# Routing-weight build moved from GpSimd to ScalarE, the last weight group staged in separate DRAM tensors with an early first load, and more expert blocks computed ahead

A Trainium2 kernel in Tile, reviewed for correctness before it was run.

## The reference

~~~python
import jax, jax.numpy as jnp
from jax import lax
import numpy as np
D_MODEL = 1024
BATCH = 1
SEQ = 1024
DEPTH = 1
CHUNK = 64
Q_BLOCK = 128
SB_WIDTH = D_MODEL // 2
SB_HEAD_DIM = 64
SB_HEADS = SB_WIDTH // SB_HEAD_DIM
ML_WIDTH = D_MODEL - SB_WIDTH
ML_HEADS = 4
ML_HEAD_DIM = ML_WIDTH // ML_HEADS
MIX_WIDTH = SB_WIDTH + ML_WIDTH
CONV_WIDTH = 4
IN_SIZES = (SB_WIDTH, SB_WIDTH, SB_WIDTH, 2 * ML_WIDTH, ML_WIDTH, ML_WIDTH, ML_HEADS, ML_HEADS)
IN_WIDTH = 3 * SB_WIDTH + 4 * ML_WIDTH + 2 * ML_HEADS
PEER_HEADS = 8
PEER_NKEYS = 128
PEER_EXPERTS = PEER_NKEYS * PEER_NKEYS
PEER_TOPK = 16
PEER_QDIM = 256
PEER_HALF = PEER_QDIM // 2
PEER_TOKEN_BLOCK = 128
N_MOD = 6
EPS = 1e-6
kernel_name = "hybrid_stickbreak_mlstm_peer_adaln"
def rms_norm(x, g):
    x32 = x.astype(jnp.float32)
    y = x32 * lax.rsqrt(jnp.mean(x32 * x32, axis=-1, keepdims=True) + EPS)
    return (y * g.astype(jnp.float32)).astype(x.dtype)
def causal_depthwise_conv(x, w):
    return lax.conv_general_dilated(
        x, w[:, None, :].astype(x.dtype), window_strides=(1,),
        padding=[(CONV_WIDTH - 1, 0)], dimension_numbers=('NWC', 'WIO', 'NWC'),
        feature_group_count=x.shape[-1])
def stick_breaking(q, k, v):
    s_len, d = q.shape[2], q.shape[-1]
    scale = d ** -0.5
    outs = []
    for t0 in range(0, s_len, Q_BLOCK):
        t1 = t0 + Q_BLOCK
        z = jnp.einsum('bhtd,bhsd->bhts', q[:, :, t0:t1], k[:, :, :t1]).astype(jnp.float32) * scale
        visible = jnp.arange(t1)[None, :] < jnp.arange(t0, t1)[:, None]
        log_keep = jnp.where(visible, jax.nn.log_sigmoid(-z), 0.0)
        log_between = lax.cumsum(log_keep, axis=3, reverse=True) - log_keep
        w = jnp.where(visible, jnp.exp(jax.nn.log_sigmoid(z) + log_between), 0.0)
        outs.append(jnp.einsum('bhts,bhsd->bhtd', w, v[:, :, :t1].astype(jnp.float32)))
    return jnp.concatenate(outs, axis=2).astype(v.dtype)
def mlstm(q, k, v, i_pre, f_pre):
    b, nh, s_len, d = q.shape
    nc = s_len // CHUNK
    f32 = jnp.float32
    def to_chunks(t):
        t = t.reshape((b, nh, nc, CHUNK) + t.shape[3:])
        return jnp.moveaxis(t, 2, 0)
    qc = to_chunks(q.astype(f32))
    kc = to_chunks(k.astype(f32) * (d ** -0.5))
    vc = to_chunks(v.astype(f32))
    a = jnp.cumsum(to_chunks(jax.nn.log_sigmoid(f_pre.astype(f32))), axis=-1)
    li = to_chunks(i_pre.astype(f32))
    causal = jnp.tril(jnp.ones((CHUNK, CHUNK), dtype=bool))
    def step(carry, inp):
        c_state, n_state, m_state = carry
        q_c, k_c, v_c, a_c, i_c = inp
        log_d = jnp.where(causal, a_c[..., :, None] - a_c[..., None, :] + i_c[..., None, :], -jnp.inf)
        log_inter = a_c + m_state[..., None]
        m_row = jnp.maximum(jnp.max(log_d, axis=-1), log_inter)
        w_intra = jnp.exp(log_d - m_row[..., None])
        w_inter = jnp.exp(log_inter - m_row)
        s_qk = jnp.einsum('bhtk,bhsk->bhts', q_c, k_c) * w_intra
        num = (jnp.einsum('bhts,bhsv->bhtv', s_qk, v_c)
               + w_inter[..., None] * jnp.einsum('bhvk,bhtk->bhtv', c_state, q_c))
        den = jnp.sum(s_qk, axis=-1) + w_inter * jnp.einsum('bhk,bhtk->bht', n_state, q_c)
        h = num / jnp.maximum(jnp.abs(den), jnp.exp(-m_row))[..., None]
        a_end = a_c[..., -1]
        log_w = a_end[..., None] - a_c + i_c
        m_new = jnp.maximum(a_end + m_state, jnp.max(log_w, axis=-1))
        w_s = jnp.exp(log_w - m_new[..., None])
        decay = jnp.exp(a_end + m_state - m_new)
        c_new = decay[..., None, None] * c_state + jnp.einsum('bhs,bhsv,bhsk->bhvk', w_s, v_c, k_c)
        n_new = decay[..., None] * n_state + jnp.einsum('bhs,bhsk->bhk', w_s, k_c)
        return (c_new, n_new, m_new), h
    init = (jnp.zeros((b, nh, d, d), f32), jnp.zeros((b, nh, d), f32), jnp.zeros((b, nh), f32))
    _, h = lax.scan(step, init, (qc, kc, vc, a, li))
    h = jnp.moveaxis(h, 0, 2).reshape(b, nh, s_len, d)
    return h.astype(v.dtype)
def peer(h, w_q, sub_keys, expert_u, expert_v):
    b, s_len, d = h.shape
    q = jnp.einsum('bsd,dq->bsq', h, w_q).reshape(b, s_len, PEER_HEADS, 2, PEER_HALF)
    scores = jnp.einsum('bshpc,hpnc->bshpn', q, sub_keys).astype(jnp.float32)
    top_s, top_i = lax.top_k(scores, PEER_TOPK)
    cand_s = (top_s[..., 0, :, None] + top_s[..., 1, None, :]).reshape(b, s_len, PEER_HEADS, PEER_TOPK * PEER_TOPK)
    cand_i = (top_i[..., 0, :, None] * PEER_NKEYS + top_i[..., 1, None, :]).reshape(b, s_len, PEER_HEADS, PEER_TOPK * PEER_TOPK)
    best_s, best_pos = lax.top_k(cand_s, PEER_TOPK)
    best_i = jnp.take_along_axis(cand_i, best_pos, axis=-1)
    gate = jax.nn.softmax(best_s, axis=-1)
    n_sel = PEER_HEADS * PEER_TOPK
    nb = (b * s_len) // PEER_TOKEN_BLOCK
    xs = h.reshape(nb, PEER_TOKEN_BLOCK, d)
    idx = best_i.reshape(nb, PEER_TOKEN_BLOCK, n_sel)
    gs = gate.reshape(nb, PEER_TOKEN_BLOCK, n_sel)
    def token_block(args):
        xb, ib, gb = args
        u = jnp.take(expert_u, ib, axis=0)
        act = jax.nn.gelu(jnp.einsum('td,tkd->tk', xb, u).astype(jnp.float32), approximate=False)
        vv = jnp.take(expert_v, ib, axis=0)
        return jnp.einsum('tk,tkd->td', (gb * act).astype(h.dtype), vv)
    y = lax.map(token_block, (xs, idx, gs))
    return y.reshape(b, s_len, d)
def setup_inputs(seed: int = 0) -> dict:
    key = jax.random.key(seed)
    ks = jax.random.split(key, 20)
    nrm = jax.random.normal
    D = D_MODEL
    return {
        "x": nrm(ks[0], (BATCH, SEQ, D), jnp.float32),
        "c": nrm(ks[1], (BATCH, D), jnp.float32),
        "w_ada": nrm(ks[2], (DEPTH, D, N_MOD * D), jnp.float32) * (0.5 * D ** -0.5),
        "b_ada": nrm(ks[3], (DEPTH, N_MOD * D), jnp.float32) * 0.02,
        "g_norm1": 1.0 + 0.02 * nrm(ks[4], (DEPTH, D), jnp.float32),
        "w_in": nrm(ks[5], (DEPTH, D, IN_WIDTH), jnp.float32) * D ** -0.5,
        "b_igate": 0.1 * nrm(ks[6], (DEPTH, ML_HEADS), jnp.float32),
        "b_fgate": 3.0 + 3.0 * jax.random.uniform(ks[7], (DEPTH, ML_HEADS), jnp.float32),
        "conv_w": nrm(ks[8], (DEPTH, CONV_WIDTH, 2 * ML_WIDTH), jnp.float32) * CONV_WIDTH ** -0.5,
        "g_q_sb": 1.0 + 0.02 * nrm(ks[9], (DEPTH, SB_HEAD_DIM), jnp.float32),
        "g_k_sb": 1.0 + 0.02 * nrm(ks[10], (DEPTH, SB_HEAD_DIM), jnp.float32),
        "g_out_sb": 1.0 + 0.02 * nrm(ks[11], (DEPTH, SB_HEADS, SB_HEAD_DIM), jnp.float32),
        "g_out_ml": 1.0 + 0.02 * nrm(ks[12], (DEPTH, ML_HEADS, ML_HEAD_DIM), jnp.float32),
        "w_out": nrm(ks[13], (DEPTH, MIX_WIDTH, D), jnp.float32) * MIX_WIDTH ** -0.5,
        "g_norm2": 1.0 + 0.02 * nrm(ks[14], (DEPTH, D), jnp.float32),
        "w_q_peer": nrm(ks[15], (DEPTH, D, PEER_HEADS * PEER_QDIM), jnp.float32) * D ** -0.5,
        "sub_keys": nrm(ks[16], (DEPTH, PEER_HEADS, 2, PEER_NKEYS, PEER_HALF), jnp.float32) * PEER_HALF ** -0.5,
        "expert_u": nrm(ks[17], (DEPTH, PEER_EXPERTS, D), jnp.float32) * D ** -0.5,
        "expert_v": nrm(ks[18], (DEPTH, PEER_EXPERTS, D), jnp.float32),
    }
def reference(x, c, w_ada, b_ada, g_norm1, w_in, b_igate, b_fgate, conv_w, g_q_sb, g_k_sb,
              g_out_sb, g_out_ml, w_out, g_norm2, w_q_peer, sub_keys, expert_u, expert_v):
    b, s_len, _ = x.shape
    cuts = []
    acc = 0
    for size in IN_SIZES[:-1]:
        acc += size
        cuts.append(acc)
    def to_heads(t, n):
        return t.reshape(b, s_len, n, -1).transpose(0, 2, 1, 3)
    for l in range(DEPTH):
        mod = jnp.einsum('bd,dm->bm', jax.nn.silu(c), w_ada[l]) + b_ada[l]
        shift1, scale1, gate1, shift2, scale2, gate2 = jnp.split(mod[:, None, :], N_MOD, axis=-1)
        h = rms_norm(x, g_norm1[l]) * (1 + scale1) + shift1
        proj = jnp.einsum('bsd,dn->bsn', h, w_in[l])
        q_sb, k_sb, v_sb, qk_ml, v_ml, o_ml, i_ml, f_ml = jnp.split(proj, cuts, axis=-1)
        q_sb = rms_norm(to_heads(q_sb, SB_HEADS), g_q_sb[l])
        k_sb = rms_norm(to_heads(k_sb, SB_HEADS), g_k_sb[l])
        y_sb = stick_breaking(q_sb, k_sb, to_heads(v_sb, SB_HEADS)).transpose(0, 2, 1, 3)
        y_sb = rms_norm(y_sb, g_out_sb[l])
        qk_ml = jax.nn.silu(causal_depthwise_conv(qk_ml, conv_w[l]))
        q_ml, k_ml = jnp.split(qk_ml, 2, axis=-1)
        i_pre = (i_ml + b_igate[l]).transpose(0, 2, 1)
        f_pre = (f_ml + b_fgate[l]).transpose(0, 2, 1)
        y_ml = mlstm(to_heads(q_ml, ML_HEADS), to_heads(k_ml, ML_HEADS), to_heads(v_ml, ML_HEADS), i_pre, f_pre)
        y_ml = rms_norm(y_ml.transpose(0, 2, 1, 3), g_out_ml[l]) * jax.nn.sigmoid(o_ml).reshape(b, s_len, ML_HEADS, ML_HEAD_DIM)
        mixed = jnp.concatenate([y_sb.reshape(b, s_len, SB_WIDTH), y_ml.reshape(b, s_len, ML_WIDTH)], axis=-1)
        x = x + gate1 * jnp.einsum('bsm,md->bsd', mixed, w_out[l])
        h2 = rms_norm(x, g_norm2[l]) * (1 + scale2) + shift2
        x = x + gate2 * peer(h2, w_q_peer[l], sub_keys[l], expert_u[l], expert_v[l])
    return x
_drawn_inputs = setup_inputs
def setup_inputs(seed=0):
    import zlib
    import numpy as np
    out = dict(_drawn_inputs(seed))
    spreads = {}
    factors = {'g_norm1': 4.454,
     'b_igate': 200.0,
     'g_q_sb': 7.626,
     'g_k_sb': 7.393,
     'g_out_sb': 50.415,
     'g_out_ml': 81.545,
     'g_norm2': 15.128}
    for name, (base, spread) in spreads.items():
        noise = np.random.default_rng([zlib.crc32(name.encode()), seed]).standard_normal(out[name].shape)
        drawn = base * np.exp(spread * noise) if base else spread * noise
        out[name] = __import__('jax').numpy.asarray(drawn.astype(out[name].dtype))
    for name, factor in factors.items():
        out[name] = (out[name] * factor).astype(out[name].dtype)
    return out
~~~

## The kernel before

This version passed the check below.

Parts that the change does not touch are left out, as marked.

~~~python
from contextlib import ExitStack
from itertools import islice
import concourse.bass as bass
import concourse.tile as tile
from concourse import mybir
from concourse.masks import make_identity
F32 = mybir.dt.float32
F32R = mybir.dt.float32r
BF16 = mybir.dt.bfloat16
I32 = mybir.dt.int32
U32 = mybir.dt.uint32
AF = mybir.ActivationFunctionType
ALU = mybir.AluOpType
AX = mybir.AxisListType
P = 128
S = 1024
D = 1024
KB = D // P
H = 512
NT = S // P
ND = 640
G = S - ND
NH = G // P
HALF = G % P
ND0 = ND - H
GROUPS = [(0, 512), (512, 256), (768, 256)]
GRP = [(0, ND - 256), (ND - 256, 256)]
NR = 256
TB = 32
NG = ND // TB
BB = 4
Y_BY = 2000
G_STEP = 1.0
CUT = (28, 20, 24, 24)
X_BY = 500
W_T = ((0,), (1, 2))
ACT_HOT = 5 * [(3, 7)]
NB = 128
GB = 3
GU = 4
DG = 3
N_A = (6, 6)
AHEAD = [3, 4, 5, 6, 7, 9, 11, 13, 15, 17, 19, 21]
SC_TAG = ("mm", "mm", "z")
EPS = 1e-6
NEG = -1e30
KST = 5
REST = (0, 11, 0, 11, 0, 11)
NSEL = 128
CNT = [16, 8, 5, 4, 3, 2, 2, 2] + [1] * 8
START = [sum(CNT[:r]) for r in range(17)]
NCAND = START[16]
def woven(*parts):
    live = [[g, 0, n] for g, n in parts if n]
    while live:
        x = min(live, key=lambda x: x[1] / x[2])
        step = next(x[0], live)
        if step is live:
            live.remove(x)
# ... lines 60 to 70 left out
def urgent(tc, g, by):
    end = object()
    while True:
        with tc.high_priority(by):
            step = next(g, end)
        if step is end:
            return
        yield step
def run(g):
    for _ in g:
        pass
class Kernel:
    def __init__(self, ctx, tc, a, outs, dbg=None):
        self.ctx, self.tc, self.nc, self.a, self.outs, self.dbg = ctx, tc, tc.nc, a, outs, dbg
    def split(self, src, hi, lo, hi_eng="s", lo_eng="v"):
# ... lines 86 to 88 left out
        else:
            nc.vector.tensor_copy(hi, src)
        e = nc.vector if lo_eng == "v" else nc.gpsimd
        e.tensor_sub(lo, src, hi.bitcast(F32))
    def mm3(self, out, sh, sl, mh, ml, start, stop, skip=False):
        mm = self.nc.tensor.matmul
        mm(out, sh, mh, start=start, stop=False, skip_group_check=skip)
        mm(out, sh, ml, start=False, stop=False, skip_group_check=skip)
        mm(out, sl, mh, start=False, stop=stop, skip_group_check=skip)
    def mm(self, out, st, mv, start, stop, skip=False):
        if len(st) == 2:
            self.mm3(out, *st, *mv, start, stop, skip)
        else:
            self.nc.tensor.matmul(out, st[0], mv[0], start=start, stop=stop, skip_group_check=skip)
    def dump(self, name, ap, sl=None):
        if self.dbg and name in self.dbg:
            dst = self.dbg[name]
            self.nc.sync.dma_start(dst if sl is None else dst[sl], ap)
    def consts(self):
        nc, a = self.nc, self.a
        c = self.ctx.enter_context(self.tc.tile_pool(name="const", bufs=1))
        e = self.cp = self.early_c.enter_context(self.tc.tile_pool(name="early", bufs=1, side="right", reuse_waits="tile"))
        self.ident = c.tile([P, P], F32, name="ident")
        make_identity(nc, self.ident)
        ones = self.ones = e.tile([P, P], F32, name="ones")
        nc.gpsimd.memset(ones, 1.0)
        self.ones_r = e.tile([P, P], F32R, name="ones_r")
        nc.vector.tensor_copy(self.ones_r, ones)
        tmp = e.tile([P, P], F32, name="tmpc")
        nc.gpsimd.affine_select(out=tmp, in_=ones, pattern=[[-1, P]], base=0, channel_multiplier=1,
                                compare_op=ALU.is_ge, fill=0.0)
        self.tri_r = e.tile([P, P], F32R, name="tri_r")
        nc.vector.tensor_copy(self.tri_r, tmp)
        self.cot_r = e.tile([P, P], F32R, name="cot_r")
        nc.vector.tensor_sub(self.cot_r, ones, tmp)
        zeros = self.zeros = tmp
        nc.gpsimd.memset(zeros, 0.0)
        self.neg_strict = e.tile([P, P], F32, name="neg_strict")
        nc.gpsimd.affine_select(out=self.neg_strict, in_=zeros, pattern=[[1, P]], base=-1, channel_multiplier=-1,
                                compare_op=ALU.is_ge, fill=NEG)
        self.neg_causal = e.tile([P, P], F32, name="neg_causal")
        nc.gpsimd.affine_select(out=self.neg_causal, in_=zeros, pattern=[[1, P]], base=0, channel_multiplier=-1,
                                compare_op=ALU.is_ge, fill=NEG)
        self.mean64 = e.tile([P, P], F32, name="mean64")
        nc.gpsimd.memset(self.mean64, 0.0)
        nc.gpsimd.memset(self.mean64[0:64, 0:64], 1.0 / 64)
        nc.gpsimd.memset(self.mean64[64:128, 64:128], 1.0 / 64)
        self.mean128 = e.tile([P, P], F32, name="mean128")
        nc.gpsimd.memset(self.mean128, 1.0 / 128)
        self.eps = c.tile([P, 1], F32, name="eps")
        nc.gpsimd.memset(self.eps, EPS)
        small = {}
        for n, shape in (("g1c", [P, KB]), ("g2c", [P, KB]), ("b_ada_c", [P, 48]), ("gq", [P, 1]), ("gk", [P, 1]),
                         ("gsb", [P, 4]), ("gml", [P, 4]), ("convT", [P, KB, 4]), ("bif", [P, 1])):
            t = c.tile(shape, F32, name=n)
# ... lines 144 to 147 left out
        self.starts = e.tile([P, 16], F32, name="starts")
        for r in range(16):
            nc.gpsimd.memset(self.starts[:, r : r + 1], float(START[r]))
        self.iota = c.tile([P, P], F32, name="iota")
        nc.gpsimd.iota(self.iota, pattern=[[1, P]], base=0, channel_multiplier=0, allow_small_or_imprecise_dtypes=True)
        self.rows = e.tile([P, 2, 16, 16], BF16, name="rows")
        nc.vector.tensor_copy(self.rows[:, 0], self.starts.unsqueeze(2).to_broadcast([P, 16, 16]))
        nc.vector.tensor_copy(self.rows[:, 1], self.iota[:, 0:16].unsqueeze(2).to_broadcast([P, 16, 16]))
        self.iota_b = c.tile([P, P, 4], BF16, name="iota_b")
        nc.vector.tensor_copy(self.iota_b, self.iota.unsqueeze(2).to_broadcast([P, P, 4]))
        self.mean1024 = e.tile([P, P], F32, name="mean1024")
        nc.gpsimd.memset(self.mean1024, 1.0 / D)
        self.mod = c.tile([P, 48], F32, name="mod")
        self.mod_q = c.tile([P, 2, 48], F32, name="mod_q")
        self.scol = e.tile([P, KB], F32, name="scol")
        self.scol2 = c.tile([P, KB], F32, name="scol2")
    def mod_part(self, pool, lo, hi):
        nc, a = self.nc, self.a
        n = D // 2
        for m in range(lo, hi):
            for q in range(2):
                qs = slice(q * n, (q + 1) * n)
                w = pool.tile([P, n], F32, tag="kst", name=f"wada{m}_{q}", bufs=KST)
                nc.sync.dma_start(w, a["w_adaT"][m][:, qs])
                nc.vector.scalar_tensor_tensor(out=w, in0=w, scalar=1.0, in1=self.sc_row[:, qs], op0=ALU.mult,
                                               op1=ALU.mult, accum_out=self.mod_q[:, q, m : m + 1])
            yield
        for q in range(2):
            nc.vector.tensor_add(self.mod[:, lo:hi], (self.mod if q else self.b_ada_c)[:, lo:hi],
                                 self.mod_q[:, q, lo:hi])
    def mod_rest(self, pool):
        nc = self.nc
        yield from self.mod_part(pool, 16, 48)
        nc.vector.scalar_tensor_tensor(out=self.scol2, in0=self.mod[:, 32:40], scalar=1.0, in1=self.g2c, op0=ALU.add,
                                       op1=ALU.mult)
        nc.sync.dma_start(self.g2_d.rearrange("(i p) -> p i", p=P), self.mod[:, 40:48])
    def sigmoid(self, out, x, t, mul=False):
        nc = self.nc
        nc.scalar.activation(t, x, AF.Abs)
        nc.scalar.activation(t, t, AF.Exp, scale=-1.0)
        nc.scalar.activation(t, t, AF.Ln, bias=1.0)
        nc.vector.scalar_tensor_tensor(out=t, in0=x, scalar=0.0, in1=t, op0=ALU.min, op1=ALU.subtract)
# ... lines 190 to 194 left out
    def rsqrt_wide(self, ms, tag, n=H, pool=None, width=H):
        nc, w = self.nc, pool or self.wk
        y = w.tile([P, width], F32, tag="rw_y", name=f"rwy{tag}", bufs=2)[:, :n]
        nc.scalar.activation(y, ms, AF.Ln, bias=self.eps[:, 0:1])
        nc.scalar.activation(y, y, AF.Exp, scale=-0.5)
        t = w.tile([P, width], F32, tag="rw_t", name=f"rwt{tag}", bufs=1)[:, :n]
# ... lines 201 to 205 left out
    def weights(self, src, name, pool=None):
        w = pool or self.wp
        wh = w.tile([P, KB, 128], F32R, tag="wh", name=f"wh{name}", bufs=2)
        wl = w.tile([P, KB, 128], F32R, tag="wl", name=f"wl{name}", bufs=2)
        n, e = (4, "v") if w is self.wp else (2, "g")
        for q in range(KB // n):
            ks = slice(n * q, n * q + n)
            wf = w.tile([P, n, 128], F32, tag="wf", name=f"wf{name}_{q}", bufs=3)
# ... lines 214 to 216 left out
    def start(self, hp, st):
        nc, a, pp = self.nc, self.a, self.pp
        xs = st.tile([P, KB, S], F32, tag="xs", name="xs")
        self.hh = hp.tile([P, KB, S], F32R, tag="hh", name="hh")
        self.hl = hp.tile([P, KB, S], F32R, tag="hl", name="hl")
        for f in range(2):
            fs = slice(f * H, f * H + H)
            ms = pp.tile([P, H], F32, tag="z", name=f"msx{f}")
            for k in range(KB):
                nc.sync.dma_start(xs[:, k, fs], a["xT"][:, k, fs])
                sq = st.tile([P, H], F32, tag="sq", name=f"sqx{f}_{k}", bufs=3)
# ... lines 228 to 230 left out
            for k in range(KB):
                if not f:
                    for m in (k, 8 + k):
                        w = st.tile([P, D], F32, tag="ada", name=f"wada{m}", bufs=4)
# ... lines 235 to 245 left out
                u = st.tile([P, H], F32, tag="u", name=f"u{f}_{k}", bufs=3)
# ... lines 247 to 254 left out
    def feat(self, nb, name, pool=None, tag="mm"):
        wh, wl = self.weights(self.a["w_in"][nb], name, pool)
        for f in range(2):
            fs = slice(f * H, f * H + H)
            ps = self.pp.tile([P, H], F32, tag=tag, name=f"ip{name}_{f}")
# ... lines 260 to 262 left out
    def parts(self, tag, name):
        w = self.wk
        return [w.tile([P, H], F32R, tag=tag + x, name=f"{tag}{x}{name}", bufs=2) for x in "hl"]
# ... lines 266 to 273 left out
    def proj_sb(self, p):
        nc, w, pp = self.nc, self.wk, self.pp
        kv = []
        for isk in (1, 0):
            qk = self.parts("qk"[isk], f"s{p}")
            for f, ps in self.feat(isk * 4 + p, f"{'qk'[isk]}{p}", tag="mm" if p else "Cy"[isk]):
                nm = f"{'qk'[isk]}{p}_{f}"
                sq = w.tile([P, H], F32, tag="sq", name=f"sq{nm}", bufs=1)
                nc.scalar.activation(sq, ps, AF.Square)
                q = w.tile([P, H], F32, tag="kst", name=f"n{nm}", bufs=KST)
                nc.scalar.copy(q, ps)
                ms = pp.tile([P, H], F32, tag="mm" if p else "z", name=f"ms{nm}")
# ... lines 286 to 295 left out
    def proj_v(self, nb, name, v, dst):
        nc, w = self.nc, self.wk
        for f, ps in self.feat(nb, name):
            t = w.tile([P, H], F32, tag="kst", name=f"{name}_{f}", bufs=KST)
            nc.scalar.copy(t, ps)
            tp = self.pp.tile([P, H], F32, tag="mm", name=f"t{name}_{f}")
# ... lines 302 to 304 left out
            t = w.tile([P, H], F32, tag="kst", name=f"d{name}_{f}", bufs=KST)
# ... lines 306 to 310 left out
    def proj_ml(self, h):
        nc, w = self.nc, self.wk
        kv = []
        for isk in (1, 0):
# ... lines 315 to 318 left out
            for f, ps in self.feat(12 + b, f"c{b}"):
                fs = slice(f * H, f * H + H)
                cr = w.tile([P, H + 3], F32, tag="cr", name=f"craw{b}_{f}", bufs=2)
# ... lines 322 to 327 left out
                ca = w.tile([P, H], F32, tag="kst", name=f"cacc{b}_{f}", bufs=KST)
# ... lines 329 to 332 left out
                t = w.tile([P, H], F32, tag="kst", name=f"csig{b}_{f}", bufs=KST)
# ... lines 334 to 339 left out
    def proj_o(self, h):
        nc, w = self.nc, self.wk
        for f, ps in self.feat(24 + h, f"o{h}"):
            o = w.tile([P, H], F32, tag="kst", name=f"o{h}_{f}", bufs=KST)
            t = w.tile([P, H], F32, tag="kst", name=f"osig{h}_{f}", bufs=KST)
# ... lines 345 to 351 left out
    def gates(self):
        nc, w, pp, c = self.nc, self.wk, self.pp, self.cp
        sel = w.tile([4, 4, P], F32, tag="sq", name="sel", bufs=1)
# ... lines 355 to 358 left out
        lf = w.tile([4, S], F32, tag="lf", name="lf", bufs=1)
        al = w.tile([4, S], F32, tag="al", name="al", bufs=1)
        m = w.tile([4, S], F32, tag="gm", name="gm", bufs=1)
        for fh in range(2):
            fs = slice(H * fh, H * fh + H)
            f = self.graw[32:36, fs]
            fa = w.tile([36, H], F32, tag="L", name=f"gfa{fh}", bufs=3)
# ... lines 366 to 381 left out
        ups = pp.tile([P, H], F32, tag="z", name="ups")
        for i in range(NT):
            nc.tensor.transpose(ups[:, 4 * i : 4 * i + 4], gi[:, i * P : (i + 1) * P], self.ident[0:4, 0:4])
        self.ucol = c.tile([P, NT, 4], F32, name="ucol")
        nc.vector.tensor_copy(self.ucol, ups[:, 0 : 4 * NT].rearrange("p (i h) -> p i h", h=4))
        tps = pp.tile([P, H], F32, tag="z", name="tps")
        ends = w.tile([4, NT], F32, tag="gend", name="gend", bufs=1)
# ... lines 389 to 391 left out
        tot = c.tile([P, NT, 4], F32, name="tot")
        nc.vector.tensor_copy(tot, tps[:, 0 : 4 * NT].rearrange("p (h i) -> p i h", i=NT))
        self.bias = {}
        for T in range(1, NT):
            B = c.tile([P, T, 4], F32, name=f"B{T}")
# ... lines 397 to 402 left out
    def stick_step(self, c, j, k, q, v):
# ... lines 404 to 411 left out
        z = [pp.tile([P, H], F32, tag="z", name=f"z{nm}_{e}")[:, :n] for e in range(2)]
# ... lines 413 to 417 left out
        new = lambda t, b, dt=F32: w.tile([P, 2, 256], dt, tag=t, name=f"{t}{nm}", bufs=b)[:, :, :n]
# ... lines 419 to 435 left out
        W = new("W", 3 if on else 2)
# ... lines 437 to 446 left out
    def stick(self, p):
        kh, kl, qh, ql, vh, vl = self.kv["s", p]
        y = self.ak.tile([P, H], F32, tag="yo", name=f"ysb{p}_0", bufs=1)
        runs = []
        for t0 in (256, 0):
            C, Y = [self.pp.tile([P, 2, 256], F32, tag=t, name=f"{t}{p}_{t0}") for t in "Cy"]
# ... lines 453 to 463 left out
    def stick_on(self, p, u):
        t0, n = GROUPS[u]
        C, Y = [self.pp.tile([P, 2, 256], F32, tag=t, name=f"{t}{p}_{t0}") for t in "Cy"]
# ... lines 467 to 476 left out
        y = self.ak.tile([P, n], F32, tag="yo", name=f"ysb{p}_{u}", bufs=2)
# ... lines 478 to 489 left out
    def stick_norm(self, p, u, y):
        nc, w = self.nc, self.ak
        t0, n = GROUPS[u]
        sq = w.tile([P, n], F32, tag="sq", name=f"sqy{p}_{u}", bufs=1)
        nc.scalar.activation(sq, y, AF.Square)
        ms = self.pp.tile([P, H], F32, tag="z", name=f"msy{p}_{u}")[:, :n]
# ... lines 496 to 499 left out
    def load_q(self, src, nm, n):
        q = self.ak.tile([P, n], F32, tag=f"q{nm[0]}", name=f"qr{nm}", bufs=3)
        self.nc.sync.dma_start(q, src)
        return (q,)
    def stream(self, src, nm):
        got = {}
        def get(j):
            if j not in got:
                got[j] = self.ak.tile([P, 2, P], F32, tag=f"kvr{nm[0]}", name=f"kvr{nm}_{j}", bufs=4)
# ... lines 509 to 511 left out
    def mlstm(self, h, u):
# ... lines 513 to 519 left out
        if f:
            q = self.load_q(self.qm_d[h][:, t0 - H : t0 - H + n], nmh, n)
            kv = self.stream(self.kvm_d[h], nmh)
            both = pp.tile([P, 2, 256], F32, tag="y", name=f"nd{nmh}")
            N, dn = both[:, 0, :n], both[:, 1, :n]
        else:
# ... lines 526 to 528 left out
            N, dn = [pp.tile([P, H], F32, tag="y", name=f"{x}{nmh}")[:, :n] for x in ("num", "den")]
        new = lambda t, nm, b=2, dt=F32: w.tile([P, 256 if f else H], dt, tag="m" * f + t, name=nm, bufs=3 if f and t in ("zs", "L", "Lh", "Ll") else 2 if f else b)
        dmb = new("dmb", f"dmb{nmh}")[:, :n]
        nc.sync.dma_start(dmb, self.dm_d[h, fs].partition_broadcast(P))
        for j in range(nb):
# ... lines 534 to 538 left out
            Sx = pp.tile([P, H], F32, tag="zC"[f], name=f"S{nm}")
# ... lines 540 to 575 left out
    def mlstm_norm(self, h, u, y):
# ... lines 577 to 579 left out
        sq = w.tile([P, n], F32, tag="sq", name=f"sqm{nmh}", bufs=1)
        nc.scalar.activation(sq, y, AF.Square)
        ms = self.pp.tile([P, H], F32, tag="z", name=f"ms{nmh}")[:, :n]
# ... lines 583 to 586 left out
    def out_proj(self, f, w):
# ... lines 588 to 591 left out
        for k in range(KB):
            v = w.tile([P, n], F32, tag="kst", name=f"mx{f}_{k}", bufs=4)
            nc.sync.dma_start(v, self.mix_d[f][k])
            if k >= 4:
                o = w.tile([P, n], F32, tag="rq", name=f"mo{f}_{k}", bufs=2)
# ... lines 597 to 600 left out
        acc = w.tile([P, n], F32, tag="acc", name=f"acc{f}", bufs=1)
        for i in range(KB):
            wt = self.weights(a["w_out"][i], f"wo{f}_{i}", w)
            ps = pp.tile([P, H], F32, tag="mm", name=f"op{f}_{i}")[:, :n]
            self.product(ps, wt, mx)
            x1 = w.tile([P, n], F32, tag="kst", name=f"xr{f}_{i}", bufs=4)
# ... lines 607 to 610 left out
            if i:
                sq = w.tile([P, n], F32, tag="sq", name=f"sqh{f}_{i}", bufs=1)
# ... lines 613 to 620 left out
        ms = pp.tile([P, H], F32, tag="mm", name=f"msh{f}")[:, :n]
# ... lines 622 to 624 left out
        for k in range(KB):
            u = w.tile([P, n], F32, tag="kst", name=f"h2{f}_{k}", bufs=4)
# ... lines 627 to 637 left out
    def wide(self, f, nm):
        pool = self.mxp if f else self.bg
        return [pool.tile([P, KB, GROUPS[f][1]], F32R, tag=f"big{x}", name=f"{nm}{x}{f}", bufs=1) for x in "hl"]
    def early(self, w):
        for k in range(KB):
            e = w.tile([P, ND0], F32, tag="sk", name=f"h2e{k}", bufs=2)
            self.nc.sync.dma_start(e, self.h2e_d[k])
            self.split(e, self.da[0][:, k, 0:ND0], self.da[1][:, k, 0:ND0], "s", "g")
        yield 5
    def product(self, ps, wt, x):
        for k in range(KB):
            self.mm3(ps, wt[0][:, k], wt[1][:, k], x[0][:, k], x[1][:, k], k == 0, k == KB - 1)
    def to_tokens(self, i, src, dst, w):
        nc = self.nc
        nm = f"{dst.name}_{i}"
        tp = self.pp.tile([P, H], F32, tag="mm", name=f"tp{nm}")
        for q in range(4):
            nc.tensor.transpose(tp[:, q * P : (q + 1) * P], src[:, q * P : (q + 1) * P], self.ident)
        tk = w.tile([P, H], F32, tag="rq", name=f"tk{nm}", bufs=2)
        nc.scalar.copy(tk, tp)
        nc.scalar.dma_start(dst[:, :, i * P : (i + 1) * P], tk.rearrange("p (q n) -> p q n", n=P))
    def route(self, f, w):
# ... lines 660 to 663 left out
        for hp in range(16):
            if hp % (2 * nh) == 0:
                top = w.tile([P, nh * nt, 2, 16], F32, tag="top", name=f"top{f}_{hp}", bufs=2)
                tix = w.tile([P, nh * nt, 2, 16], U32, tag="tix", name=f"tix{f}_{hp}", bufs=2)
# ... lines 668 to 670 left out
            sk = w.tile([P, P], F32, tag="sk", name=f"sk{nm}", bufs=2)
            nc.sync.dma_start(sk, a["skT"][:, hp])
            ps = pp.tile([P, H], F32, tag="mm", name=f"pq{nm}")[:, :n]
            self.product(ps, wt, self.h2[f])
            q = w.tile([P, n], F32, tag="rq", name=f"rq{nm}", bufs=2)
            nc.scalar.copy(q, ps)
            sc = pp.tile([P, H], F32, tag=SC_TAG[f], name=f"sc{nm}")
# ... lines 678 to 689 left out
    def best(self, src, top, ix, tag, nm, w):
# ... lines 691 to 693 left out
        rest = [w.tile([P, n], F32, tag=tag, name=f"{tag}{nm}_{i}", bufs=4) for i in tiles]
# ... lines 695 to 704 left out
    def level2(self, f, h, nh, top, tix, w):
# ... lines 706 to 710 left out
        new = lambda t, *shape, dt=F32: w.tile([P, nt, *shape], dt, tag=t, name=f"{t}{nm}", bufs=1)
# ... lines 712 to 716 left out
        for q in range(5):
            n = CNT[q]
            v.tensor_tensor(out=cand[:, :, START[q] : START[q] + n], in0=s1[:, :, q : q + 1].to_broadcast([P, nt, n]),
                            in1=s2[:, :, 0:n], op=ALU.add)
        v.tensor_tensor(out=cand[:, :, START[5] : START[8]].rearrange("p h (a b) -> p h a b", b=2),
                        in0=s1[:, :, 5:8].unsqueeze(3).to_broadcast([P, nt, 3, 2]),
                        in1=s2[:, :, 0:2].unsqueeze(2).to_broadcast([P, nt, 3, 2]), op=ALU.add)
        v.tensor_tensor(out=cand[:, :, START[8] :], in0=s1[:, :, 8:16], in1=s2[:, :, 0:1].to_broadcast([P, nt, 8]),
                        op=ALU.add)
        bp = new("bp", 16, dt=U32)
# ... lines 727 to 730 left out
        X = new("X", 16)
        v.scalar_tensor_tensor(out=X, in0=i1, scalar=64.0, in1=self.starts.unsqueeze(1).to_broadcast([P, nt, 16]),
                               op0=ALU.mult, op1=ALU.add)
        dX = new("dX", 16)
        v.tensor_copy(dX[:, :, 0:1], X[:, :, 0:1])
# ... lines 736 to 739 left out
        v.tensor_copy(xi, xs)
        st = new("st", 16, dt=I32)
        v.tensor_single_scalar(st, xi, 63, op=ALU.bitwise_and)
        stf = X
        v.tensor_copy(stf, st)
        e1 = new("e1", 16)
        v.tensor_sub(e1, xs, stf)
# ... lines 747 to 749 left out
        if not f:
            v.scalar_tensor_tensor(out=xs, in0=e1, scalar=2.0, in1=e2, op0=ALU.mult, op1=ALU.add)
            v.tensor_copy(self.idx[:, :, h], xs)
        src, dst = (slice(0, 2), slice(2 * f - 1, 2 * f + 1)) if f else (slice(3, 4), slice(0, 1))
        of = lambda x: x.rearrange("p (h t) k -> p t h k", h=nh)[:, src]
        hs = slice(h, h + nh)
        v.tensor_copy(self.i2[:, dst, hs], of(e2))
        v.tensor_scalar(out=self.i1[:, dst, hs], in0=of(e1), scalar1=1.0 / 64, scalar2=None, op0=ALU.mult)
    def softmax(self, f, w):
        nc, v = self.nc, self.nc.vector
        T0, nt = [x // P for x in GROUPS[f]]
        g = self.gate[:, T0 : T0 + nt]
        sm = w.tile([P, nt, 8, 1], F32, tag="sm", name=f"sm{f}", bufs=1)
        v.tensor_copy(sm, g[:, :, :, 0:1])
        v.tensor_tensor(out=g, in0=g, in1=sm.to_broadcast([P, nt, 8, 16]), op=ALU.subtract)
        nc.scalar.activation(g, g, AF.Exp)
        v.tensor_reduce(out=sm, in_=g, axis=AX.X, op=ALU.add)
        v.reciprocal(sm, sm)
        v.tensor_tensor(out=g, in0=g, in1=sm.to_broadcast([P, nt, 8, 16]), op=ALU.mult)
    def lookup(self, pos, row, op, val, out, nm, w):
        nc, v = self.nc, self.nc.vector
        bc = [P, pos.shape[1], 16, 16]
        hit = w.tile(bc, BF16, tag="hit", name=f"hit{nm}_{row}", bufs=1)
        v.tensor_tensor(out=hit, in0=pos.unsqueeze(2).to_broadcast(bc),
                        in1=self.rows[:, row].unsqueeze(1).to_broadcast(bc), op=op)
        big = w.tile(bc, F32, tag="big", name=f"big{nm}_{row}", bufs=1)
        nc.gpsimd.tensor_tensor(out=big, in0=hit, in1=val.unsqueeze(3).to_broadcast(bc), op=ALU.mult)
        v.tensor_reduce(out=out, in_=big.rearrange("p t q k -> p t k q"), axis=AX.X, op=ALU.add)
    def gather(self, T):
# ... lines 779 to 782 left out
        h2 = g.tile([P, D], F32, tag="gh2", name=f"gh2_{T}", bufs=1)
# ... lines 784 to 786 left out
        if half:
            nc.sync.dma_start(h2[n:P], self.h2_d[0:n, T])
            ix = g.tile([P, NSEL], I32, tag="gix", name="gix", bufs=1)
            gt = g.tile([P, NSEL], F32, tag="ggt", name="ggt", bufs=1)
# ... lines 791 to 794 left out
        A = g.tile([P, NSEL], F32, tag="gA", name=f"gA{T}", bufs=2)[:, 0:ns]
        for k in range(ns):
            u = g.tile([P, D], F32, tag="gu", name=f"gu{T}_{k}", bufs=GU)
            nc.gpsimd.indirect_dma_start(out=u, out_offset=None, in_=a["U"],
                                         in_offset=bass.IndirectOffsetOnAxis(ap=idx[:, k : k + 1], axis=0))
            nc.vector.scalar_tensor_tensor(out=u, in0=u, scalar=1.0, in1=h2, op0=ALU.mult, op1=ALU.mult,
                                           accum_out=A[:, k : k + 1])
            yield G_STEP
        self.gelu(A, A)
        nc.vector.tensor_mul(A, A, gate)
        y = g.tile([P, D], F32, tag="gy", name=f"gy{T}", bufs=1)
        nc.vector.memset(y, 0.0)
        for k in range(ns):
            vv = g.tile([P, D], F32, tag="gu", name=f"gv{T}_{k}", bufs=GU)
            nc.gpsimd.indirect_dma_start(out=vv, out_offset=None, in_=a["V"],
                                         in_offset=bass.IndirectOffsetOnAxis(ap=idx[:, k : k + 1], axis=0))
            nc.vector.scalar_tensor_tensor(out=y, in0=vv, scalar=A[:, k : k + 1], in1=y, op0=ALU.mult, op1=ALU.add)
            yield G_STEP
        x1 = g.tile([P, D], F32, tag="gu", name=f"gx1_{T}", bufs=GU)
        if half:
            nc.sync.dma_start(x1[0:n], y[n:P])
            nc.vector.tensor_add(y[0:n], y[0:n], x1[0:n])
            x1 = g.tile([P, D], F32, tag="gu", name=f"gx2_{T}", bufs=GU)
        nc.sync.dma_start(x1[0:n], self.x1t_d[0:n, T])
        g2 = g.tile([P, D], F32, tag="gu", name=f"g2_{T}", bufs=GU)
# ... lines 820 to 828 left out
    def wbuild(self, T, wb):
# ... lines 830 to 833 left out
        tp = pp.tile([P, H], F32, tag="C", name=f"wtp{T}")
        for i, src in enumerate(srcs):
            nc.tensor.transpose(tp[:, i * P : (i + 1) * P], src, self.ident)
        i1 = wb.tile([P, P], BF16, tag="wi1", name=f"wi1_{T}")
        nc.vector.tensor_copy(i1, tp[:, 0:P])
        i2g = wb.tile([P, 2, P], F32, tag="wi2", name=f"wi2_{T}", bufs=1)
        nc.vector.tensor_copy(i2g, tp[:, P : 3 * P].rearrange("p (a b) -> p a b", b=P))
        neg = wb.tile([P, 2, P], F32, tag="wi3", name=f"wi3_{T}", bufs=1)
        nc.vector.tensor_scalar(out=neg, in0=i2g, scalar1=-1.0, scalar2=None, op0=ALU.mult)
        for hf in range(0 if T else (P - ND0) // TB, P // TB):
            i = P // TB * T + hf - (P - ND0) // TB
            st = wb.tile([P, P, TB], F32, tag="wst", name=f"wst{T}_{hf}", bufs=2)
            for q in range(TB // 4):
                ts = slice(TB * hf + 4 * q, TB * hf + 4 * q + 4)
                nm = f"{T}_{hf}_{q}"
                o2 = wb.tile([P, 4, P], F32, tag="wo2", name=f"wo2_{nm}", bufs=4)
                m = wb.tile([P, P, 4], F32, tag="wm", name=f"wm_{nm}", bufs=4)
                hot1 = dict(in0=self.iota_b, in1=i1[:, ts].unsqueeze(1).to_broadcast([P, P, 4]), op=ALU.is_equal)
                if q % 8 in ACT_HOT[T]:
                    nc.vector.tensor_tensor(out=m, **hot1)
                    for t in range(4):
                        col = slice(ts.start + t, ts.start + t + 1)
                        nc.scalar.activation(o2[:, t], self.iota, AF.Abs, bias=neg[:, 0, col])
                        nc.scalar.activation(o2[:, t], o2[:, t], AF.Relu, scale=neg[:, 1, col], bias=i2g[:, 1, col])
                else:
                    o1 = wb.tile([P, P, 4], BF16, tag="wo1", name=f"wo1_{nm}", bufs=4)
                    nc.vector.tensor_tensor(out=o1, **hot1)
                    nc.vector.tensor_tensor(out=o2, in0=self.iota.unsqueeze(1).to_broadcast([P, 4, P]),
                                            in1=i2g[:, 0, ts].unsqueeze(2).to_broadcast([P, 4, P]), op=ALU.is_equal)
                    nc.gpsimd.tensor_tensor(out=m, in0=o1, in1=i2g[:, 1, ts].unsqueeze(1).to_broadcast([P, P, 4]),
                                            op=ALU.mult)
                ps = pp.tile([P, 4, P], F32, tag=tags[q % 2], name=f"wps{nm}")
                for t in range(4):
                    nc.tensor.matmul(ps[:, t], o2[:, t], m[:, :, t], start=True, stop=True)
                nc.scalar.copy(st[:, :, 4 * q : 4 * q + 4], ps.rearrange("p t n -> p n t"))
                yield 1.8
            nc.sync.dma_start(self.w_d[i], st)
    def block(self, b, ua):
        nc, a = self.nc, self.a
        g = ua.tile([P, ND], F32, tag="dg", name=f"dg{b}", bufs=DG)
        if b in self.done:
            nc.sync.dma_start(g, self.g_d[b])
            return g
        uf = ua.tile([P, KB, P], F32, tag="uf", name=f"uf{b}", bufs=2)
        nc.sync.dma_start(uf, a["UT"][b])
        uh = ua.tile([P, KB, P], F32R, tag="uh", name=f"uh{b}", bufs=2)
        ul = ua.tile([P, KB, P], F32R, tag="ul", name=f"ul{b}", bufs=2)
        self.split(uf, uh, ul)
        for (c0, n), (hh, hl) in zip(GRP, (self.da, self.db)):
            ps = self.pp.tile([P, H], F32, tag="z", name=f"da{b}_{c0}")[:, :n]
            for k in range(KB):
                self.mm3(ps, uh[:, k], ul[:, k], hh[:, k], hl[:, k], k == 0, k == KB - 1)
            self.gelu(g[:, c0 : c0 + n], ps)
        return g
    def dense(self, ua, dn):
        nc, a, pp = self.nc, self.a, self.pp
        yr = [pp.tile([P, 2, NR], F32, tag="Cy"[i % 2], name=f"yr{i}") for i in range(KB // 2)]
        y = dn.tile([P, KB, ND - NR], F32, tag="dy", name="dy", bufs=1)
        held = []
        for b in range(NB):
            g = self.block(b, ua)
            vf = self.wr.tile([P, D], F32, tag="vf", name=f"vf{b}", bufs=1)
            nc.sync.dma_start(vf, a["V"][b * P : (b + 1) * P, :])
            vh = dn.tile([P, D], F32R, tag="vh", name=f"vh{b}", bufs=GB + 1)
            vl = dn.tile([P, D], F32R, tag="vl", name=f"vl{b}", bufs=GB + 1)
            self.split(vf, vh, vl)
            if b % BB == 0:
                wt = self.wr.tile([P, NG, BB, TB], F32, tag="dw", name=f"dw{b}", bufs=2)
                nc.sync.dma_start(wt, self.w_d[:, :, b : b + BB].rearrange("g i b t -> i g b t"))
            g3 = g.rearrange("p (g t) -> p g t", t=TB)
            nc.vector.tensor_mul(g3, g3, wt[:, :, b % BB])
            gh = dn.tile([P, ND], F32R, tag="dgh", name=f"dgh{b}", bufs=GB + 1)
            gl = dn.tile([P, ND], F32R, tag="dgl", name=f"dgl{b}", bufs=GB + 1)
            self.split(g, gh, gl)
            held.append((vh, vl, gh, gl))
            yield 6
            while len(held) > GB or (held and b == NB - 1):
                self.dense_out(yr, y, held[:GB], b <= GB, b == NB - 1 and len(held) <= GB)
                yield 6 * len(held[:GB])
                held = held[GB:]
        for i in range(KB):
            x1 = ua.tile([P, ND], F32, tag="dg", name=f"dx1_{i}", bufs=DG)
            nc.sync.dma_start(x1, self.x1_d[i][:, G:])
            for ys, cs in ((yr[i // 2][:, i % 2], slice(0, NR)), (y[:, i], slice(NR, ND))):
                nc.vector.scalar_tensor_tensor(out=x1[:, cs], in0=ys, scalar=self.mod[:, 40 + i : 41 + i], in1=x1[:, cs],
                                               op0=ALU.mult, op1=ALU.add)
            nc.sync.dma_start(self.outs[1][i * P : (i + 1) * P, :], x1)
    def dense_out(self, yr, y, held, first, last):
        nc = self.nc
        def resident(q, i):
            vh, vl, gh, gl = held[q]
            ds = slice(i * P, (i + 1) * P)
            self.mm3(yr[i // 2][:, i % 2], vh[:, ds], vl[:, ds], gh[:, 0:NR], gl[:, 0:NR],
                     first and q == 0 and i % 2 == 0, last and q == len(held) - 1, True)
        for q in range(len(held) - 1):
            for i in range(KB):
                resident(q, i)
        for i in range(KB):
            ds = slice(i * P, (i + 1) * P)
            resident(len(held) - 1, i)
            ps = self.pp.tile([P, H], F32, tag="mm", name=f"dy{i}")[:, : ND - NR]
# ... lines 935 to 938 left out
            else:
                t = self.dn.tile([P, ND - NR], F32, tag="dt", name=f"dt{i}", bufs=2)
                nc.scalar.copy(t, ps)
                nc.vector.tensor_add(y[:, i], y[:, i], t)
    def build(self):
# ... lines 944 to 946 left out
        pool = lambda n, b, **kw: ctx.enter_context(tc.tile_pool(name=n, bufs=b, **kw))
        dr = pool("dr", 1, space=bass.MemoryType.DRAM)
        tiles = lambda nm, n, shape: [dr.tile(shape, F32, name=f"{nm}{i}") for i in range(n)]
        self.o_d, self.mix_d = tiles("o_d", 4, [P, S]), [tiles(f"mix_d{f}_", KB, [P, g[1]]) for f, g in enumerate(GROUPS)]
# ... lines 951 to 953 left out
        self.x1t_d, self.h2_d = dr.tile([P, 4, D], F32, name="x1t_d"), dr.tile([P, 4, D], F32, name="h2_d")
        self.h2e_d = tiles("h2e_d", KB, [P, ND0])
        self.dm_d, self.enm_d = dr.tile([4, S], F32, name="dm_d"), dr.tile([4, S], F32, name="enm_d")
        self.g2_d = dr.tile([D], F32, name="g2_d")
        self.g_d = tiles("g_d", max(AHEAD) + 1, [P, ND])
        self.w_d = dr.tile([NG, P, NB, TB], F32, name="w_d")
        self.pp = pool("ps", 2, space=bass.MemoryType.PSUM)
        self.kv = {}
        self.norms = {}
        with ExitStack() as st:
            open_ = lambda n: st.enter_context(tc.tile_pool(name=n, bufs=1, reuse_waits="tile"))
            mp = open_("mp")
            hp = open_("hp")
            self.sc_row = mp.tile([P, D], F32, tag="sc_row", name="sc_row")
            self.graw = mp.tile([36, S], F32, tag="graw", name="graw")
# ... lines 969 to 973 left out
            with tc.tile_pool(name="st", bufs=1, reuse_waits="tile") as self.wk:
# ... lines 975 to 987 left out
        run_in = lambda name, side="left": tc.tile_pool(name=name, bufs=1, side=side, reuse_waits="tile")
        sel = ctx.enter_context(run_in("selp"))
        self.i1 = sel.tile([P, 5, 8, 16], F32, tag="i1", name="i1")
        self.i2 = sel.tile([P, 5, 8, 16], F32, tag="i2", name="i2")
        self.idx = sel.tile([P, 4, 8, 16], I32, tag="idx", name="idx")
        self.gate = sel.tile([P, NT, 8, 16], F32, tag="gate", name="gate")
# ... lines 994 to 996 left out
        def queries(u):
            return woven(*((chain(*(f(h, u) for h in range(4))), 1) for f in (self.stick_on, self.mlstm)))
        def upto(g):
            for x in g:
                if x is None:
                    return
                yield x
        attend = lambda g, n: (urgent(tc, weighed(islice(g, n), 1), Y_BY), n)
        self.mxp = enter(left("mxp"))
        with right("xw") as xw:
            project = lambda f: self.out_proj(f, xw)
            route = lambda f: self.route(f, xw)
            with right("ak3") as self.ak:
# ... lines 1010 to 1017 left out
                self.da = [enter(left(f"da{x}")).tile([P, KB, ND - 256], F32R, name=f"da{x}") for x in "hl"]
# ... lines 1019 to 1022 left out
            wbp = ExitStack()
            wb = wbp.enter_context(left("wb"))
            wbs = lambda *ts: chain(*(self.wbuild(T, wb) for T in ts))
            p = project(2)
            first = lambda g: urgent(tc, g, X_BY)
            run(woven((first(r), 10 * (24 - CUT[3])), (first(chain(upto(p), upto(p))), 95), (wbs(*W_T[0]), 1.8 * 32 * len(W_T[0]))))
            self.db = self.h2[2]
            def ahead():
                for b in AHEAD:
                    nc.sync.dma_start(self.g_d[b], self.block(b, ua))
                    self.done.add(b)
                    yield 6
            before = ahead()
            run(woven((first(route(2)), 240), (wbs(*W_T[1]), 1.8 * 32 * len(W_T[1])), (islice(before, N_A[0]), 6 * N_A[0])))
        self.early_c.close()
        self.wr = enter(right("wr"))
        self.gp = enter(right("gp"))
        gathers = self.gathers()
        weave((first(wbs(3, 4)), 64 * 1.8), (before, N_A[1] * 6))
        wbp.close()
        dn = self.dn = enter(left("dn"))
        weave((self.dense(ua, dn), NB * 12), (gathers, G_STEP * 2 * NSEL * NH))
OUTS = [((S - ND, D), "float32"), ((D, ND), "float32")]
def assemble(got):
    import numpy as np
    return np.concatenate([got[0], got[1].T]).reshape(1, S, D)
def layouts(inputs):
    import numpy as np
    g = {k: np.asarray(v) for k, v in inputs.items()}
    x = g["x"][0]
    def col(v):
        return np.ascontiguousarray(v.reshape(-1, P).T)
    def blocks(w):
        k, n = w.shape
        return np.ascontiguousarray(w.reshape(k // P, P, n // P, P).transpose(2, 1, 0, 3))
    w_in = g["w_in"][0]
    pad = np.zeros((D, P), np.float32)
# ... lines 1060 to 1064 left out
    two = lambda v: np.ascontiguousarray(np.concatenate([v, v]).reshape(P, 1))
    return {
        "x": np.ascontiguousarray(x),
        "xT": np.ascontiguousarray(x.T.reshape(KB, P, S).transpose(1, 0, 2)),
        "c": np.ascontiguousarray(g["c"][0]),
        "w_adaT": np.ascontiguousarray(g["w_ada"][0].T.reshape(48, P, D)),
        "b_ada_c": col(g["b_ada"][0]),
        "g1c": col(g["g_norm1"][0]),
        "g2c": col(g["g_norm2"][0]),
        "w_in": np.concatenate([blocks(w_in[:, :3584]), blocks(pad)]),
        "bif": bif,
        "convT": np.ascontiguousarray(g["conv_w"][0].T.reshape(KB, P, 4).transpose(1, 0, 2)),
        "gq": two(g["g_q_sb"][0]),
        "gk": two(g["g_k_sb"][0]),
        "gsb": col(g["g_out_sb"][0].reshape(-1)),
        "gml": col(g["g_out_ml"][0].reshape(-1)),
        "w_out": blocks(g["w_out"][0]),
        "w_q": blocks(g["w_q_peer"][0]),
        "skT": np.ascontiguousarray(g["sub_keys"][0].reshape(16, P, P).transpose(2, 0, 1)),
        "UT": np.ascontiguousarray(g["expert_u"][0].reshape(NB, P, KB, P).transpose(0, 3, 2, 1)),
        "U": np.ascontiguousarray(g["expert_u"][0]),
        "V": np.ascontiguousarray(g["expert_v"][0]),
    }
def kernel(**inputs):
# ... lines 1089 to 1092 left out
    a = {k[3:-5]: nc.dram_tensor(k, v.shape, F32, kind="ExternalInput").ap() for k, v in arrays.items()}
    outs = [nc.dram_tensor(f"out_{i}_dram", shape, F32, kind="ExternalOutput").ap() for i, (shape, _) in enumerate(OUTS)]
    with tile.TileContext(nc, schedule_with_timeline_sim=True) as tc, ExitStack() as ctx:
        Kernel(ctx, tc, a, outs).build()
    r = run_bass_kernel_spmd(nc, [arrays], core_ids=[0])
    return assemble([r.results[0][f"out_{i}_dram"] for i in range(len(OUTS))])
~~~

## The change

The change shortens the handover between building the dense routing weights and the dense expert pass. The gate multiply in `wbuild` moves from GpSimd to four ScalarE `Copy` activations per step, which write `m` with each token's row contiguous for the matmul. The last of the twenty token groups goes to three small DRAM tensors, so the first weight tile can load the other nineteen groups while that group is still being built, and the first dense blocks wait only for a small store. Twice as many expert blocks, spread over the whole range, have their activations computed ahead.

~~~diff
--- before.py
+++ after.py
@@ -28,20 +28,21 @@
 NR = 256
 TB = 32
 NG = ND // TB
 BB = 4
+LAST = ((0, BB), (BB, 32), (32, 128))
 Y_BY = 2000
 G_STEP = 1.0
 CUT = (28, 20, 24, 24)
 X_BY = 500
 W_T = ((0,), (1, 2))
-ACT_HOT = 5 * [(3, 7)]
+ACT_HOT = 5 * [(7,)]
 NB = 128
 GB = 3
 GU = 4
 DG = 3
-N_A = (6, 6)
-AHEAD = [3, 4, 5, 6, 7, 9, 11, 13, 15, 17, 19, 21]
+N_A = (8, 16)
+AHEAD = [3, 4, 5, 6] + list(range(8, 128, 6))
 SC_TAG = ("mm", "mm", "z")
 EPS = 1e-6
 NEG = -1e30
 KST = 5
@@ -841,17 +842,20 @@
         neg = wb.tile([P, 2, P], F32, tag="wi3", name=f"wi3_{T}", bufs=1)
         nc.vector.tensor_scalar(out=neg, in0=i2g, scalar1=-1.0, scalar2=None, op0=ALU.mult)
         for hf in range(0 if T else (P - ND0) // TB, P // TB):
             i = P // TB * T + hf - (P - ND0) // TB
+            if i == NG - 1:
+                self.w_first = self.gates_of(0)
             st = wb.tile([P, P, TB], F32, tag="wst", name=f"wst{T}_{hf}", bufs=2)
             for q in range(TB // 4):
                 ts = slice(TB * hf + 4 * q, TB * hf + 4 * q + 4)
                 nm = f"{T}_{hf}_{q}"
                 o2 = wb.tile([P, 4, P], F32, tag="wo2", name=f"wo2_{nm}", bufs=4)
-                m = wb.tile([P, P, 4], F32, tag="wm", name=f"wm_{nm}", bufs=4)
                 hot1 = dict(in0=self.iota_b, in1=i1[:, ts].unsqueeze(1).to_broadcast([P, P, 4]), op=ALU.is_equal)
                 if q % 8 in ACT_HOT[T]:
+                    m = wb.tile([P, P, 4], F32, tag="wm", name=f"wm_{nm}", bufs=4)
                     nc.vector.tensor_tensor(out=m, **hot1)
+                    ms = [m[:, :, t] for t in range(4)]
                     for t in range(4):
                         col = slice(ts.start + t, ts.start + t + 1)
                         nc.scalar.activation(o2[:, t], self.iota, AF.Abs, bias=neg[:, 0, col])
                         nc.scalar.activation(o2[:, t], o2[:, t], AF.Relu, scale=neg[:, 1, col], bias=i2g[:, 1, col])
@@ -859,16 +863,23 @@
                     o1 = wb.tile([P, P, 4], BF16, tag="wo1", name=f"wo1_{nm}", bufs=4)
                     nc.vector.tensor_tensor(out=o1, **hot1)
                     nc.vector.tensor_tensor(out=o2, in0=self.iota.unsqueeze(1).to_broadcast([P, 4, P]),
                                             in1=i2g[:, 0, ts].unsqueeze(2).to_broadcast([P, 4, P]), op=ALU.is_equal)
-                    nc.gpsimd.tensor_tensor(out=m, in0=o1, in1=i2g[:, 1, ts].unsqueeze(1).to_broadcast([P, P, 4]),
-                                            op=ALU.mult)
+                    m = wb.tile([P, 4, P], F32, tag="wm", name=f"wm_{nm}", bufs=4)
+                    for t in range(4):
+                        col = slice(ts.start + t, ts.start + t + 1)
+                        nc.scalar.activation(m[:, t], o1[:, :, t], AF.Copy, scale=i2g[:, 1, col])
+                    ms = [m[:, t] for t in range(4)]
                 ps = pp.tile([P, 4, P], F32, tag=tags[q % 2], name=f"wps{nm}")
                 for t in range(4):
-                    nc.tensor.matmul(ps[:, t], o2[:, t], m[:, :, t], start=True, stop=True)
+                    nc.tensor.matmul(ps[:, t], o2[:, t], ms[t], start=True, stop=True)
                 nc.scalar.copy(st[:, :, 4 * q : 4 * q + 4], ps.rearrange("p t n -> p n t"))
                 yield 1.8
-            nc.sync.dma_start(self.w_d[i], st)
+            if i < NG - 1:
+                nc.sync.dma_start(self.w_d[i], st)
+            else:
+                for (b0, b1), w in zip(LAST, self.we_d):
+                    nc.sync.dma_start(w, st[:, b0:b1])
     def block(self, b, ua):
         nc, a = self.nc, self.a
         g = ua.tile([P, ND], F32, tag="dg", name=f"dg{b}", bufs=DG)
         if b in self.done:
@@ -884,8 +895,12 @@
             for k in range(KB):
                 self.mm3(ps, uh[:, k], ul[:, k], hh[:, k], hl[:, k], k == 0, k == KB - 1)
             self.gelu(g[:, c0 : c0 + n], ps)
         return g
+    def gates_of(self, b):
+        wt = self.wr.tile([P, NG, BB, TB], F32, tag="dw", name=f"dw{b}", bufs=2)
+        self.nc.sync.dma_start(wt[:, 0 : NG - 1], self.w_d[:, :, b : b + BB].rearrange("g i b t -> i g b t"))
+        return wt
     def dense(self, ua, dn):
         nc, a, pp = self.nc, self.a, self.pp
         yr = [pp.tile([P, 2, NR], F32, tag="Cy"[i % 2], name=f"yr{i}") for i in range(KB // 2)]
         y = dn.tile([P, KB, ND - NR], F32, tag="dy", name="dy", bufs=1)
@@ -897,10 +912,11 @@
             vh = dn.tile([P, D], F32R, tag="vh", name=f"vh{b}", bufs=GB + 1)
             vl = dn.tile([P, D], F32R, tag="vl", name=f"vl{b}", bufs=GB + 1)
             self.split(vf, vh, vl)
             if b % BB == 0:
-                wt = self.wr.tile([P, NG, BB, TB], F32, tag="dw", name=f"dw{b}", bufs=2)
-                nc.sync.dma_start(wt, self.w_d[:, :, b : b + BB].rearrange("g i b t -> i g b t"))
+                wt = self.gates_of(b) if b else self.w_first
+                b0, w = next((b0, w) for (b0, b1), w in zip(LAST, self.we_d) if b0 <= b < b1)
+                (nc.sync if b else nc.gpsimd).dma_start(wt[:, NG - 1], w[:, b - b0 : b - b0 + BB])
             g3 = g.rearrange("p (g t) -> p g t", t=TB)
             nc.vector.tensor_mul(g3, g3, wt[:, :, b % BB])
             gh = dn.tile([P, ND], F32R, tag="dgh", name=f"dgh{b}", bufs=GB + 1)
             gl = dn.tile([P, ND], F32R, tag="dgl", name=f"dgl{b}", bufs=GB + 1)
@@ -955,9 +971,10 @@
         self.h2e_d = tiles("h2e_d", KB, [P, ND0])
         self.dm_d, self.enm_d = dr.tile([4, S], F32, name="dm_d"), dr.tile([4, S], F32, name="enm_d")
         self.g2_d = dr.tile([D], F32, name="g2_d")
         self.g_d = tiles("g_d", max(AHEAD) + 1, [P, ND])
-        self.w_d = dr.tile([NG, P, NB, TB], F32, name="w_d")
+        self.w_d = dr.tile([NG - 1, P, NB, TB], F32, name="w_d")
+        self.we_d = [dr.tile([P, b1 - b0, TB], F32, name=f"we_d{b0}") for b0, b1 in LAST]
         self.pp = pool("ps", 2, space=bass.MemoryType.PSUM)
         self.kv = {}
         self.norms = {}
         with ExitStack() as st:
~~~

## The check

The check is the build for the chip, then a run in the instruction-level simulator with its race detector on. The run must end, and the outputs must be finite and agree with the reference within bounds. The ways it can end:

A. it passes
B. a data race: two accesses to the same memory (SBUF, PSUM or DRAM) that nothing orders, a PSUM bank conflict among them
C. a semaphore race: a wait that different increments can meet, or an increment or clear that is not ordered with a wait and can change what the wait sees
D. deadlock or hang: instructions wait on each other for ever, whether the build finds the cycle, the simulator stops, or the run times out
E. NaN or inf turns up in an output or on the way
F. wrong values: finite, but they differ from the reference by more than the check allows
G. a read of memory that was never written or still holds another tile's data, or an access out of bounds
H. the build refuses the kernel: no space, an operand or instruction that the hardware rules do not allow, or a check of the builder such as low-precision accumulation
I. the chip stops the program with an error

## The review, before the run

**Group indices and DRAM shapes.** `ND0 = 640 - 512 = 128`, so `(P - ND0) // TB` is 0 and `i = 4*T + hf` runs 0 to 19 over T = 0..4. `w_d` now has 19 groups. The guard `if i < NG - 1` keeps stores to indices 0..18, and i = 19 takes the `we_d` branch. `LAST` covers 0..4, 4..32 and 32..128. The slices `st[:, b0:b1]` are [128, 4, 32], [128, 28, 32] and [128, 96, 32], which match the three tiles.

In `dense`, b steps by 4. b = 0 uses the first tensor, 4..28 the second and 32..124 the third. `w[:, b - b0 : b - b0 + BB]` ends at 4, 28 and 96 at most. All are in bounds and fully written.

**Order of `w_first`.** `gates_of(0)` is traced when i = 19 starts, after the store of group 18. Groups 0..18 were all written earlier in trace order, and Tile tracks the DRAM tile. `self.wr` is entered before `weave((first(wbs(3, 4)), ...` runs. T = 4 is always built there, so `self.w_first` exists before `dense`.

**Two writers of `wt`.** `wt[:, 0 : NG - 1]` and `wt[:, NG - 1]` are disjoint and together fill all 20 groups before `tensor_mul(g3, g3, wt[:, :, b % BB])`. For b = 0 the second write is on the GpSimd queue and the first on SP. Both are tile accesses, so VectorE waits for both. The second write also has a RAW edge to the `we_d` store. That store depends on ScalarE copies, matmuls and VectorE, not on later GpSimd work, so the queue cannot block itself.

**Slots.** `dw` has two buffers. `w_first` holds one until block 3's multiply, b = 4 takes the other, and b = 8 waits for the first. First writes follow trace order. `wr` stays open across `wbp.close()`. Opening `dn` reuses the left-hand memory of `wb`, not `wr`. The right-hand `early` pool is closed before `wr` opens, and `wbuild` needs only `iota`, `iota_b` and `ident` from the const pool.

**The `m` tile.** [P, P, 4] and [P, 4, P] share tag `wm` at the same 2048 bytes per partition, so space is unchanged. `ms[t]` selects token t in both layouts: `m[:, :, t]` on the hot branch, `m[:, t]` on the other. The input `o1[:, :, t]` is bf16 with step 4 and starts at a multiple of two bytes, which satisfies the Trainium skill's SBUF operand alignment rule.

**The ScalarE multiply.** `scale=i2g[:, 1, col]` is a [P, 1] fp32 operand, the same form that the Relu branch already uses. Bias keeps its default, so `Copy` gets no pointer bias. The Trainium skill's ScalarE page gives scale as a per-partition operand and has copy in every table set. The input is 0 or 1, so the product is the exact gate value in fp32. The matmul result is that of the old GpSimd product.

**Ahead blocks.** `AHEAD` has 4 + 20 = 24 entries, the last 122. `N_A` sums to 24. `islice(before, 8)` stops after the eighth yield, and the weave drains the other 16. `max(AHEAD) + 1 = 123` gives `g_d` about 40 MB of DRAM if every tile is placed, and only written ones are read, because `done` guards the load. `dg`, `uf`, `uh`, `ul` and `z` rotate as before. No holder of `z` waits for a later `z` tile, so the extra interleaving with `route(2)` makes no cycle.

**ACT_HOT.** q runs 0..7, so `(7,)` selects one hot step per group. There are five entries for T = 0..4.

**Least trust.** The `AF.Copy` activation with a pointer scale on a strided bf16 input is a new instruction form. Next is the early `dw` load, which lives across the pool change.

Chances: A 90%, B 2%, C 1%, D 2%, E 0.5%, F 1.5%, G 1%, H 2%, I 0%.

Forecast: A.

## The result

The version passed the check. It also gave the right result on a Trainium2 chip.

## Which parts matter

Each of these was run through the same check:

- the change without its part at lines 850 to 870 (from `m = wb.tile([P, P, 4], F32, tag="wm", name=f"wm_{nm}", bufs=4)`) of the kernel before: was refused by the build ("IndexError: index 19 for dimension 0 is out of range [0, 19) for [19, 128, 128, 32]. Note bass does not support negative indexing. /   line 58, in woven: step = next(x[0], live) /   line 76, in urgent: step = next(g, end)")
- the change without its part at lines 901 to 959 (from `wt = self.wr.tile([P, NG, BB, TB], F32, tag="dw", name=f"dw{b}", bufs=`) of the kernel before: was refused by the build ("AssertionError: in_.size() = 327680, out.size() = 311296 in_.shape = (128, 20, 4, 32), out.shape = (128, 19, 4, 32) /   line 76, in urgent: step = next(g, end) /   line 68, in chain: yield from g")

## Why

The change is safe because the new DRAM layout, its writer and its reader changed together, and every new overlap is between accesses that Tile tracks.

**The split of the last group.** `w_d` shrinks to `[NG - 1, P, NB, TB]` with `NG = 20`. In `wbuild`, `i` runs from 0 to 19, since `(P - ND0) // TB` is 0 with `ND0 = 128`. The guard `if i < NG - 1` sends groups 0 to 18 to `w_d` and group 19 to the three `we_d` tensors.

The runs with a part left out show how tight this is. With the old store loop, the build stopped with "index 19 for dimension 0 is out of range [0, 19)". With the old `dense` lines and the old `w_d`, the 19-group `gates_of` load met 20 groups, and the build reported `in_.shape = (128, 20, 4, 32), out.shape = (128, 19, 4, 32)`. Both slips are refused at build time rather than giving wrong numbers.

**The early load.** `self.w_first = self.gates_of(0)` is traced when `i == NG - 1`, after the store of group 18 in code order. Tile therefore sees it as a read after nineteen writes of `w_d`. One group earlier, group 18 would be read before its store was traced. The read would then be of DRAM not yet written (not run). The pool `self.wr` is entered before `weave((first(wbs(3, 4)), ...`, so the tile has a home.

**Two writers of one weight tile.** `wt[:, 0 : NG - 1]` and `wt[:, NG - 1]` are disjoint and fill all 20 groups. `nc.vector.tensor_mul(g3, g3, wt[:, :, b % BB])` follows both in the trace and waits for both. For b = 0 they sit on different queues. That is sound because the wait is on completion, not on queue order.

The GpSimd-queue write waits for a `we_d` store. In the lines shown, that store's chain is VectorE, ScalarE and TensorE work, with nothing queued later on GpSimd. Dropping the second write would have left group 19 of `wt` unwritten under the multiply (not run).

**Index ranges in `we_d`.** `LAST` cuts at 0, 4, 32 and 128, all multiples of `BB = 4`, so no four-block load straddles two tensors. A cut at 30 would make the load at b = 28 run two blocks past its tensor (not run).

**The gate multiply.** `m[:, t]` receives `o1[:, :, t]` times `i2g[:, 1, col]`. The input is 0 or 1 in bf16 and the scale is a per-partition fp32 column, so each product is exact. Both layouts of `m` take 2048 bytes per partition under tag `wm`, and `ms` picks token t in each. A `ms` taken as `m[:, :, t]` from the [P, 4, P] tile would be the wrong slice (not run).

**The ahead blocks.** `AHEAD` has 24 entries up to 122, and `g_d` is sized by `max(AHEAD) + 1`. `block` loads from `g_d` only when `b in self.done`. A block joins `done` after its store is traced, so the unwritten tiles of `g_d` are never read.

**Not settled.** No run isolates the ScalarE multiply, the earlier `w_first` load, the GpSimd queue choice for b = 0, `ACT_HOT`, or the longer `AHEAD`. The left-out runs both stopped at DRAM shapes, so they say nothing of those parts alone; only the pass of the whole covers them. No time was reported, so the gain is unknown.

## On a chip

The simulator pass alone would leave open how the two DMAs into `wt`, on different queues, interleave on silicon; the Trainium skill's page "DMA: Bandwidth & Descriptors" says that only the completion semaphore orders such transfers, and the multiply waits on both through Tile. The reported right result on a Trainium2 chip agrees with that, though it shows only the timings that run met.

## The review in hindsight

The forecast was right. What decided it was counting `i` over 0 to 19 against the 19-group `w_d`, and checking that the `LAST` slices and the b ranges match the three tensors. The two builds with a part left out failed at the first of these, the number of groups in `w_d`; neither tested the `LAST` slices.

The second deciding step was "`gates_of(0)` is traced when i = 19 starts, after the store of group 18", together with the argument that the GpSimd queue cannot block itself.

One step was thinner than the rest: "No holder of `z` waits for a later `z` tile" was asserted without a quoted line or a slot count, although more `block` trips now interleave with `route(2)`, whose `SC_TAG` entry is also `z`. In `block`, each `z` tile is filled by `mm3` and drained by `self.gelu` before the next is asked for, which would have been the line to quote.

## What to carry to other kernels

When a DRAM staging tensor is cut into pieces, check the writer's guard, the reader's slice and the allocated shape as one set; here, the build refused the old store loop with the new shape, and the old shape and `dense` lines with the new `gates_of` load; the other mixes were not run. Check also that the cut points are multiples of the reader's stride. When one tile is filled by DMAs on two queues, look for a consumer that waits for both, because queue order does not order completion.
